# A change to a kernel

A Trainium2 kernel in Tile. Each change is traced through the code before it is run; then its result is given, and at the end why.

## The inputs

From the reference program:

~~~python
D_MODEL = 1024
BATCH = 1
SEQ = 1024
DEPTH = 2
DEC_BATCH = 1
DEC_SEQ = 64
PAST_LEN = 128
CHUNK = 64
N_META = 16
N_MIXERS = 2
N_GDN_LAYERS = (DEPTH + 1) // 2
N_RWKV_LAYERS = DEPTH // 2
EPS = 1e-6
D_FF = -(-8 * D_MODEL // (3 * 256)) * 256
GDN_HEADS = 8
GDN_DK = 128
GDN_DV = 128
GDN_KDIM = GDN_HEADS * GDN_DK
GDN_VDIM = GDN_HEADS * GDN_DV
GDN_QKV = 2 * GDN_KDIM + GDN_VDIM
GDN_IN = GDN_QKV + GDN_VDIM + 2 * GDN_HEADS
CONV_W = 4
RWKV_N = 64
RWKV_HEADS = D_MODEL // RWKV_N
D_DECAY_LORA = max(32, int(round(1.8 * D_MODEL ** 0.5 / 32)) * 32)
D_AAA_LORA = max(32, int(round(1.8 * D_MODEL ** 0.5 / 32)) * 32)
D_GATE_LORA = max(32, int(round(0.6 * D_MODEL ** 0.8 / 32)) * 32)
N_MU = 6
GN_EPS = 64e-5
kernel_name = 'hybrid_gdn_rwkv7_stream_step'
_first_inputs = setup_inputs
_narrow_inputs = setup_inputs
~~~

The reference program's inputs, by name, type and shape:

~~~text
x_prompt: float32 [1, 1024, 1024]
x_sample: float32 [1, 64, 1024]
cache_gdn_conv: float32 [1, 1, 3, 3072]
state_gdn: float32 [1, 1, 8, 128, 128]
cache_rwkv_shift: float32 [1, 1, 1, 1024]
state_rwkv: float32 [1, 1, 16, 64, 64]
meta_tokens: float32 [16, 1024]
norm_mix: float32 [2, 1024]
norm_ffn: float32 [2, 1024]
norm_final: float32 [1024]
gdn_w_in: float32 [1, 1024, 4112]
gdn_conv_w: float32 [1, 4, 3072]
gdn_a_log: float32 [1, 8]
gdn_dt_bias: float32 [1, 8]
gdn_o_norm: float32 [1, 128]
gdn_w_out: float32 [1, 1024, 1024]
rwkv_mu: float32 [1, 6, 1024]
rwkv_w0: float32 [1, 1024]
rwkv_w1: float32 [1, 1024, 64]
rwkv_w2: float32 [1, 64, 1024]
rwkv_a0: float32 [1, 1024]
rwkv_a1: float32 [1, 1024, 64]
rwkv_a2: float32 [1, 64, 1024]
rwkv_g1: float32 [1, 1024, 160]
rwkv_g2: float32 [1, 160, 1024]
rwkv_k_k: float32 [1, 1024]
rwkv_k_a: float32 [1, 1024]
rwkv_r_k: float32 [1, 16, 64]
rwkv_w_r: float32 [1, 1024, 1024]
rwkv_w_k: float32 [1, 1024, 1024]
rwkv_w_v: float32 [1, 1024, 1024]
rwkv_w_o: float32 [1, 1024, 1024]
rwkv_ln_w: float32 [1, 1024]
rwkv_ln_b: float32 [1, 1024]
ffn_w_gate: float32 [2, 1024, 2816]
ffn_w_up: float32 [2, 1024, 2816]
ffn_w_down: float32 [2, 2816, 1024]
~~~

## The kernel

This version passes the check below. Parts that the changes do not touch are left out, as marked.

~~~python
import math
from contextlib import ExitStack
import concourse.bass as bass
import concourse.tile as tile
from concourse import mybir
from concourse.masks import make_identity
from concourse._compat import with_exitstack
F32 = mybir.dt.float32
F32R = mybir.dt.float32r
AF = mybir.ActivationFunctionType
ALU = mybir.AluOpType
PSUM = bass.MemoryType.PSUM
DRAM = bass.MemoryType.DRAM
P = 128
D = 1024
KT = 8
T = 1104
LEAD = 16
SEQ = 1024
DEC = 64
SPL = LEAD + SEQ
FF = 2816
# ... lines 23 to 28 stand in the diff
    nc = tc.nc
    ins = dict(zip(_INS, aps))
    outs = aps[len(_INS):len(_INS) + len(_OUTS)]
    (y_prompt, y_sample, p_conv, p_gst, p_shift, p_rst, s_conv, s_gst, s_shift, s_rst) = outs
    _n = [0]
    def uid(s):
        _n[0] += 1
        return f"{s}{_n[0]}"
    cp = ctx.enter_context(tc.tile_pool(name="cp", bufs=1))
    wp = None
    def set_wp(es, raw, wb):
        nonlocal wp
        wp = es.enter_context(tc.tile_pool(name=uid("wp"), bufs=wb, reuse_waits="tile"))
        rawb[0] = raw
# ... lines 43 to 49 left out
    def psA():
        return pp.tile([P, 512], F32, tag="A", bufs=pb["A"], name=uid("psA"))
    def psB():
        return pp.tile([P, 512], F32, tag="B", bufs=pb["B"], name=uid("psB"))
    def psC():
        return pp.tile([P, 512], F32, tag="C", bufs=pb["C"], name=uid("psC"))
    ident = cp.tile([P, P], F32, name="ident")
    make_identity(nc, ident)
# ... lines 58 to 68 left out
    def lnexp_tables():
        nc_pre = tc.keep_in_program_order(nc.scalar.preload_act_table_set("natural_log_exp_and_others"))
        return tc.issue_after(nc_pre.ins)
    def pool(es, name, bufs=1, **kw):
        return es.enter_context(tc.tile_pool(name=uid(name), bufs=bufs, reuse_waits="tile", **kw))
# ... lines 74 to 76 left out
    def wunit(src):
        a = src.shape[1] if len(src.shape) == 3 else 1
        raw = wp.tile([P, D], F32, tag="raw", bufs=rawb[0], name=uid("raw"))
        dst = raw.rearrange("p (a b) -> p a b", a=a) if a > 1 else raw
        nc.sync.dma_start(dst, src)
        h = wp.tile([P, KT, P], F32R, tag="wh", name=uid("wh"))
        l = wp.tile([P, KT, P], F32R, tag="wl", name=uid("wl"))
# ... lines 84 to 87 left out
    def mm3(ps, w, x, ks, n, first=True, last=True):
# ... lines 89 to 95 left out
    with ExitStack() as es:
        set_ps(es, C=1)
        pst = pool(es, "pst")
        st = pst.tile([40, P], F32, name="st")
        nc.sync.dma_start(st[0:16], ins["norm_mix"].rearrange("l (k p) -> (l k) p", p=P))
        nc.sync.dma_start(st[16:32], ins["norm_ffn"].rearrange("l (k p) -> (l k) p", p=P))
        nc.sync.dma_start(st[32:40], ins["norm_final"].rearrange("(k p) -> k p", p=P))
        ps = psC()
        nc.tensor.transpose(ps[:, :40], st, ident[:40, :40])
        nc.vector.tensor_copy(par, ps[:, :40])
    g_mix = [par[:, 0:8], par[:, 8:16]]
    g_ffn = [par[:, 16:24], par[:, 24:32]]
    g_fin = par[:, 32:40]
    def load_x(xT, done=()):
        with ExitStack() as es:
            xi = pool(es, "xi", 4)
            for i in range(9):
                t = xi.tile([P, D], F32, tag="xi", name=uid("xi"))
                if i == 0:
                    nc.sync.dma_start(t[0:16], ins["meta_tokens"])
                    nc.sync.dma_start(t[16:128], ins["x_prompt"][0, 0:112])
                    rows = P
                elif i < 8:
                    nc.sync.dma_start(t, ins["x_prompt"][0, 128 * i - 16:128 * i + 112])
                    rows = P
                else:
                    nc.sync.dma_start(t[0:16], ins["x_prompt"][0, 1008:1024])
                    nc.sync.dma_start(t[16:80], ins["x_sample"][0])
                    rows = 80
                for q in range(2):
                    ps = psB()
                    v = ps.rearrange("p (a b) -> p a b", a=4)
                    for j in range(4):
                        k = 4 * q + j
                        nc.tensor.transpose(v[:, j, :rows], t[:rows, k * P:(k + 1) * P], ident[:rows, :rows])
                    dst = xT[:, 4 * q:4 * q + 4, i * P:i * P + rows]
                    if q:
                        nc.scalar.copy(dst, v[:, :, :rows])
                    else:
                        nc.vector.tensor_copy(dst, v[:, :, :rows])
                if i % 3 == 2 and done:
                    done(i // 3)
    def rms(tp, xs, n):
        ps = psC()
        for q in range(2):
            sq = tp.tile([P, 4, 384], F32, tag="sq", bufs=2, name=uid("sq"))
            nc.scalar.activation(sq[:, :, :n], xs[:, 4 * q:4 * q + 4], AF.Square)
            for j in range(4):
                nc.tensor.matmul(ps[:, :n], ones_d, sq[:, j, :n], start=q + j == 0, stop=q * j == 3)
        r = tp.tile([P, 384], F32, tag="rs", bufs=2, name=uid("rs"))
        nc.scalar.activation(r[:, :n], ps[:, :n], AF.Ln, bias=eps_t)
        nc.scalar.activation(r[:, :n], r[:, :n], AF.Exp, scale=-0.5)
        return r
    def norm_split(tp, hp, xT, gam, c0, n):
        xs = xT[:, :, c0:c0 + n]
        r = rms(tp, xs, n)
        h = hp.tile([P, KT, n], F32R, tag=f"hnh{c0}", bufs=1, name=uid("hnh"))
        l = hp.tile([P, KT, n], F32R, tag=f"hnl{c0}", bufs=1, name=uid("hnl"))
        for q in range(4):
            y = tp.tile([P, 2, 384], F32, tag="hy", bufs=2, name=uid("hy"))
            for j in range(2):
                k = 2 * q + j
# ... lines 158 to 171 stand in the diff
            hp = pool(es, f"hn{layer}", 1)
            tp = pool(es, f"ff{layer}", 2)
            hn = [None] * len(pieces)
            es2 = ExitStack()
            np_ = pool(es2, f"nt{layer}", 2)
            for grp in range(11):
                hid = []
                for gi, (c0, n) in enumerate(pieces):
                    hid.append((tp.tile([P, 2, 384], F32R, tag="hh", bufs=4, name=uid("hh")),
                                tp.tile([P, 2, 384], F32R, tag="hl", bufs=4, name=uid("hl"))))
                for f in range(2):
                    c = (2 * grp + f) * P
                    ug, uu = colunit(wg, c), colunit(wu, c)
                    if grp + f == 0:
                        with lnexp_tables():
                            hn = [norm_split(np_, hp, xT, g_ffn[layer], c0, n) for c0, n in pieces]
                        es2.close()
                    for gi, (c0, n) in enumerate(pieces):
                        pg, pu = psA(), psA()
                        mm3(pg[:, :n], ug, hn[gi], range(KT), n)
                        mm3(pu[:, :n], uu, hn[gi], range(KT), n)
# ... lines 193 to 199 left out
                for gi, (c0, n) in enumerate(pieces):
                    for m in range(KT):
# ... lines 202 to 206 left out
                        nc.vector.tensor_tensor(xT[:, m, c0:c0 + n], xT[:, m, c0:c0 + n], pd[:, :n], ALU.add)
                    if grp == 10 and fin and gi:
                        fin(fp, xT, gi - 1)
                if grp == 10 and fin:
                    fin(fp, xT, len(pieces) - 1)
    def final(tp, xT, gi):
        c0, n = LIVE[gi]
        xs = xT[:, :, c0:c0 + n]
        with lnexp_tables():
            r = rms(tp, xs, n)
        blocks = []
        t0 = 0
        while t0 < n:
            c = c0 + t0
            w = min(P, n - t0)
            if c < SPL:
                w = min(w, SPL - c)
            blocks.append((t0, c, w, tp.tile([P, D], F32, tag="fo", bufs=4, name=uid("fo"))))
            t0 += w
        for q in range(2):
            yt = tp.tile([P, 4, 384], F32, tag="sq", bufs=2, name=uid("fy"))
            for j in range(4):
                k = 4 * q + j
                nc.vector.scalar_tensor_tensor(yt[:, j, :n], xs[:, k], g_fin[:, k:k + 1], r[:, :n], ALU.mult, ALU.mult)
            for t0, c, w, o in blocks:
                ps = psA()
                for j in range(4):
                    nc.tensor.transpose(ps[:w, j * P:(j + 1) * P], yt[:, j, t0:t0 + w], ident)
                nc.scalar.copy(o[:w, 512 * q:512 * q + 512], ps[:w])
        for t0, c, w, o in blocks:
            dst = y_prompt[0, c - LEAD:c - LEAD + w] if c < SPL else y_sample[0, c - SPL:c - SPL + w]
            nc.sync.dma_start(dst, o[:w])
    def weave(*gens):
        st = [[0, n, q] for n, q in gens]
        while st:
            s = min(st, key=lambda e: e[0] / e[1])
            s[0] += 1
            try:
                next(s[2])
            except StopIteration:
                st.remove(s)
    def then(*gens):
        for q in gens:
            yield from q
    def base_inverse(tp, d, beta, res):
        a = tp.tile([P, 32, 32], F32, tag="b32a", bufs=1, name=uid("b32a"))
        nc.vector.transpose(a.rearrange("p i j -> p (i j)"), d.rearrange("p n i -> p i n"))
        if beta is not None:
# ... lines 255 to 258 left out
        for j in range(31):
# ... lines 260 to 265 left out
            if j % 2:
                yield
# ... lines 268 to 272 left out
        yield
    def gdn(hn, dr):
        w_in = ins["gdn_w_in"][0]
        with ExitStack() as es:
# ... lines 277 to 303 left out
            with ExitStack() as es2:
# ... lines 305 to 316 left out
                raw = wp.tile([P, D], F32, tag="raw", bufs=rawb[0], name=uid("raw"))
# ... lines 318 to 321 left out
                wh = wp.tile([P, KT, P], F32R, tag="wh", name=uid("wh"))
# ... lines 323 to 352 left out
                G = qr[0:8]
# ... lines 354 to 391 left out
            def conv_silu(s, h):
                f = s * 8 + h
                prev = None
                for g, n, ps in proj(f * P):
                    if g == 0:
                        pre = pre0[f % 2]
                        nc.scalar.copy(pre[:, 51:387], ps[:, :336])
                        L = 384
                    else:
                        pre = tp.tile([P, 390], F32, tag="pre", bufs=2, name=uid("pre"))
# ... lines 402 to 454 left out
                    at = tp.tile([P, 9, P], F32, tag="at", bufs=3, name=uid("at"))
# ... lines 456 to 577 left out
    def gdn_chain(dr, dx, xT):
        egl = gkeep[:, 0:80].rearrange("p (a b) -> p a b", b=10)
        onorm = gkeep[:, 80:81]
        w_out = ins["gdn_w_out"][0]
        with ExitStack() as es:
            tp = pool(es, "gch", 2)
            ss = tp.tile([P, 8, P], F32, tag="ss", bufs=1, name="gss")
            nc.sync.dma_start(ss, ins["state_gdn"][0, 0].rearrange("h k v -> k h v"))
            S_ = [None, None]
            for g, (c0, n) in enumerate(FULL):
                yh = tp.tile([P, KT, 384], F32R, tag="yh", name=uid("gyh"))
                yl = tp.tile([P, KT, 384], F32R, tag="yl", name=uid("gyl"))
                for w in range(3 * g, 3 * g + 3):
                    t = {}
                    for k in ("VB", "TT", "KN", "KD", "QK", "QG", "SZ"):
# ... lines 593 to 595 left out
                        nc.sync.dma_start(t[k], dr[k][w])
                    for hf in range(2):
# ... lines 598 to 602 left out
                        else:
                            ps = psA()
                            pv = ps.rearrange("p (h c) -> p h c", c=P)
                            for j, h in enumerate(hs):
# ... lines 607 to 612 left out
                            for j, h in enumerate(hs):
                                nc.vector.scalar_tensor_tensor(pw[:, j], pv[:, j], dqc[:, w, h:h + 1], t["VB"][:, h],
                                                               ALU.mult, ALU.add)
                        ps = psA()
                        pv = ps.rearrange("p (h c) -> p h c", c=P)
                        for j, h in enumerate(hs):
# ... lines 619 to 621 left out
                        if w < 8:
                            ps = psA()
                            pv = ps.rearrange("p (h c) -> p h c", c=P)
                            for j, h in enumerate(hs):
# ... lines 626 to 629 left out
                            else:
                                for j, h in enumerate(hs):
                                    nc.vector.scalar_tensor_tensor(s2[:, j], S[:, j], egl[:, h, w:w + 1], pv[:, j],
                                                                   ALU.mult, ALU.add)
                            S_[hf] = s2
                        else:
                            for i, dst in enumerate((p_gst, s_gst)):
# ... lines 637 to 639 left out
                                for j, h in enumerate(hs):
                                    nc.tensor.matmul(pv[:, j], t["KD"][r, h], vn[r, j], start=True, stop=True)
                                s2 = tp.tile([P, 4, P], F32, tag=f"S{hf}", name=uid("S"))
                                for j, h in enumerate(hs):
                                    nc.vector.scalar_tensor_tensor(s2[:, j], ss[:, h] if i else S[:, j],
                                                                   egl[:, h, 8 + i:9 + i], pv[:, j], ALU.mult, ALU.add)
                                nc.sync.dma_start(dst[0, 0, hsl].rearrange("h k v -> k h v"), s2)
                        po = psB()
                        ov = po.rearrange("p (h c) -> p h c", c=P)
                        for j, h in enumerate(hs):
# ... lines 650 to 657 left out
                        ps = psC()
# ... lines 659 to 667 left out
                nc.sync.dma_start(xT[:, :, c0:c0 + n], dx[:, :, c0:c0 + n])
                oproj(w_out, (yh[:, :, 384 - n:], yl[:, :, 384 - n:]), xT, c0, n)
    def oproj(w, hl, xT, c0, n):
        for m in range(KT):
            u = colunit(w, m * P)
            ps = psC()
            mm3(ps[:, :n], u, hl, range(KT), n)
            nc.vector.tensor_tensor(xT[:, m, c0:c0 + n], xT[:, m, c0:c0 + n], ps[:, :n], ALU.add)
    def outproj(w, dy, xT, pieces):
        with ExitStack() as es:
            tp = pool(es, "op", 2)
            for g, (c0, n) in enumerate(pieces):
                y = tp.tile([P, KT, 384], F32, tag="oy", bufs=1, name=uid("oy"))
                nc.sync.dma_start(y[:, :, :n], dy[:, :, g * 384 + 384 - n:(g + 1) * 384].rearrange("f p c -> p f c"))
                h = tp.tile([P, KT, 384], F32R, tag="oh", name=uid("oh"))
                l = tp.tile([P, KT, 384], F32R, tag="ol", name=uid("ol"))
                for q in range(4):
                    split(h[:, 2 * q:2 * q + 2, :n], l[:, 2 * q:2 * q + 2, :n], y[:, 2 * q:2 * q + 2, :n])
                oproj(w, (h, l), xT, c0, n)
    def rwkv_consts(rc):
        c = {}
        st = rc.tile([112, P], F32, name="rst")
        rows = [("rwkv_mu", 48)] + [(k, 8) for k in ("rwkv_w0", "rwkv_a0", "rwkv_k_k", "rwkv_k_a", "rwkv_r_k",
                                                     "rwkv_ln_w", "rwkv_ln_b", "cache_rwkv_shift")]
        o = 0
        for k, m in rows:
            a = ins[k][0]
            if k == "rwkv_mu":
# ... lines 696 to 698 left out
            elif k == "cache_rwkv_shift":
                a = a[0].rearrange("o (k p) -> (o k) p", p=P)
            else:
                a = a.rearrange("(k p) -> k p", p=P)
            nc.sync.dma_start(st[o:o + m], a)
            c[k] = o
            o += m
        prm = rc.tile([P, 112], F32, name="prm")
        ps = psB()
# ... lines 708 to 749 stand in the diff
            omu = rp.tile([P, 48], F32, name="omu")
            o = pc["rwkv_mu"]
            nc.vector.tensor_scalar(omu, prm[:, o:o + 48], -1.0, 1.0, ALU.mult, ALU.add)
            ka1 = rp.tile([P, 8], F32, name="ka1")
            o = pc["rwkv_k_a"]
            nc.vector.tensor_scalar(ka1, prm[:, o:o + 8], -1.0, 1.0, ALU.mult, ALU.add)
            bd1 = rp.tile([P, P], F32, name="bd1")
            nc.gpsimd.memset(bd1, 0.0)
# ... lines 758 to 761 left out
            nc.gpsimd.memset(sm[:, :, 0:1], 0.0)
            ev0 = [rp.tile([P, 384], F32, name=f"ev0{i}") for i in range(2)]
            for i in range(2):
                nc.gpsimd.memset(ev0[i][:, 0:48], 0.0)
            mp = pool(es, "rm", 2)
            cnt = [0, 0, 0]
            def mix(s, g, tg):
                tp, tag, w = tg
# ... lines 770 to 786 stand in the diff
                if name == "SW":
                    i = 2 if g else 1
                    e = (sv1 if g else sv0)[cnt[i] % 2]
                    cnt[i] += 1
                    if g == 0:
                        nc.scalar.activation(e[:, 0, 49:65], ps[:, 0:16], func, bias=bias)
                        nc.scalar.activation(e[:, 1:6, 1:65], ps[:, 16:n].rearrange("p (c t) -> p c t", t=64), func, bias=bias)
                    else:
                        nc.scalar.activation(e[:, :, 1:65], ps[:, :n].rearrange("p (c t) -> p c t", t=64), func, bias=bias)
                    nc.sync.dma_start(dr["SW"][f, :, 6 * g:6 * g + 6], e)
                else:
                    if g == 0:
                        e = ev0[cnt[0] % 2]
                        cnt[0] += 1
                    else:
                        e = mp.tile([P, 384], F32, tag="ev", name=uid("ev"))
                    if func == AF.Copy:
                        nc.scalar.copy(e[:, 384 - n:], ps[:, :n])
# ... lines 805 to 822 stand in the diff
                def rep(src, nrep):
                    raw = wp.tile([P, D], F32, tag="raw", bufs=rawb[0], name=uid("raw"))
                    m = src.shape[2]
                    for i in range(nrep):
                        nc.sync.dma_start(raw.rearrange("p (k c) -> p k c", k=KT)[:, :, i * m:(i + 1) * m], src)
                    h = wp.tile([P, KT, P], F32R, tag="wh", name=uid("wh"))
                    l = wp.tile([P, KT, P], F32R, tag="wl", name=uid("wl"))
# ... lines 830 to 832 left out
                    raw = wp.tile([P, D], F32, tag="raw", bufs=rawb[0], name=uid("raw"))
# ... lines 834 to 838 left out
                hid = [lp.tile([P, T], F32R, tag=f"hid{i}", bufs=1, name=uid("hid")) for i in range(1 if R == 64 else 3)]
                for g, (c0, n) in enumerate(FULL):
                    m = mix(s, g, (lp, "lm", 384))
                    c = slice(c0, c0 + n)
                    for ui, u in enumerate(us):
                        ps = psA()
                        mm3(ps[:, :n], u, m, range(KT), n)
                        t = lp.tile([P, 384], F32, tag="lt", bufs=1, name=uid("lt"))
                        if func == AF.Copy:
# ... lines 848 to 861 left out
                    yield
                if R == 64:
                    raw = rep2(w2, 2)
                    h = wp.tile([P, KT, P], F32R, tag="wh", name=uid("wh"))
                    l = wp.tile([P, KT, P], F32R, tag="wl", name=uid("wl"))
                    split(h.rearrange("p a b -> p (a b)"), l.rearrange("p a b -> p (a b)"), raw)
                    terms = [(h, hid[0]), (l, hid[0])]
                else:
                    h, l = wunit(w2[0:128])
                    raw = rep2(w2[128:160], 4)
                    h2 = wp.tile([P, KT, P], F32R, tag="wh", name=uid("wh"))
                    hf = h2.rearrange("p a b -> p (a b)")
                    nc.scalar.copy(hf, raw)
                    nc.vector.tensor_tensor(hf[64:128], raw[64:128], hf[64:128].bitcast(F32), ALU.subtract)
                    terms = [(h, hid[0]), (h, hid[1]), (l, hid[0]), (h2, hid[2])]
                for f in range(8):
                    for g, (c0, n) in enumerate(FULL):
                        ps = psA()
# ... lines 880 to 888 stand in the diff
                sv1 = [lp.tile([P, 6, 65], F32, tag=f"sv1{i}", bufs=1, name=f"sv1{i}") for i in range(2)]
# ... lines 890 to 905 stand in the diff
            for t in kk0 + k20:
                nc.gpsimd.memset(t[:, 0:48], 0.0)
            def tmp(tag, shape=None):
                return tp.tile(shape or [P, 384], F32, tag=tag, name=uid(tag))
            def load(tag, k, f, g):
                t = tmp(tag)
                nc.sync.dma_start(t, dr[k][f, :, g * 384:(g + 1) * 384])
# ... lines 913 to 915 left out
            def post_k(ps, n, g, f):
                o = 384 - n
                A = load("l0", "A", f, g)
                sw = tmp("sw", [P, 390])
                nc.sync.dma_start(sw, dr["SW"][f, :, 6 * g:6 * g + 6].rearrange("p a b -> p (a b)"))
                sq = tmp("sq")
                nc.scalar.activation(sq[:, :n], ps[:, :n], AF.Square, scale=col("rwkv_k_k", f))
                pn = psC()
# ... lines 924 to 927 left out
                nc.vector.scalar_tensor_tensor(kk[:, o:], ps[:, :n], col("rwkv_k_k", f), sq[:, :n], ALU.mult, ALU.mult)
                nc.scalar.activation(k2[:, o:], A[:, o:], AF.Identity, scale=col("rwkv_k_a", f), bias=ka1[:, f:f + 1])
                nc.vector.tensor_tensor(k2[:, o:], k2[:, o:], ps[:, :n], ALU.mult)
                nc.vector.tensor_tensor(A, A, kk, ALU.mult)
                l = sw.rearrange("p (c t) -> p c t", t=65)
                nc.vector.tensor_tensor_scan(sw, sm.rearrange("p a b -> p (a b)"), sw, 0.0, ALU.mult, ALU.add)
# ... lines 934 to 937 left out
                nc.gpsimd.tensor_copy(plb[:, f, 6 * g:6 * g + 6], c3(pq)[:, :, 63])
                cs = slice(g * 384, (g + 1) * 384)
                nc.sync.dma_start(dr["PQ"][f, :, cs], pq)
                nc.vector.tensor_tensor(pe, kk, pe, ALU.mult)
                nc.sync.dma_start(dr["KR"][0, f, :, cs], pe)
                bh, kh = tmp("bh"), tmp("kh")
                nc.vector.tensor_tensor(bh, A, pi, ALU.mult)
                nc.sync.dma_start(dr["BK"][0, f, :, cs], bh)
                nc.vector.tensor_tensor(kh, k2, pi, ALU.mult)
                nc.sync.dma_start(dr["BK"][1, f, :, cs], kh)
            def post_r(ps, n, g, f):
                o = 384 - n
                cs = slice(g * 384, (g + 1) * 384)
                pq, kh, V = load("pq", "PQ", f, g), tmp("kh"), load("l0", "V", f, g)
                nc.sync.dma_start(kh, dr["BK"][1, f, :, cs])
                rt = kk0[f % 2] if g == 0 else tmp("kk")
                nc.vector.tensor_tensor(rt[:, o:], ps[:, :n], pq[:, o:], ALU.mult)
                nc.sync.dma_start(dr["KR"][1, f, :, cs], rt)
                rb = tmp("k2")
                nc.vector.scalar_tensor_tensor(rb, rt, col("rwkv_r_k", f), kh, ALU.mult, ALU.mult)
                pn = psC()
                nc.tensor.matmul(pn[:, :384], bd1, rb, start=True, stop=True)
# ... lines 960 to 965 stand in the diff
                for _ in dense(0, ins["rwkv_w_r"][0], post_r):
                    pass
    def rwkv_b(col, plb, dr):
        HR = (slice(0, 64), slice(64, 128))
        w_o = ins["rwkv_w_o"][0]
        with ExitStack() as es:
            set_wp(es, 2, 1)
# ... lines 973 to 979 left out
            nc.vector.tensor_tensor(cen, ident, bd64, ALU.subtract)
            mk = one([P, 2, 64], "rmk")
            nc.gpsimd.memset(mk, 1.0)
            for r in HR:
                for i, op in enumerate((ALU.is_gt, ALU.is_ge)):
# ... lines 985 to 998 left out
            nc.sync.dma_start(sst, ins["state_rwkv"][0, 0].rearrange("(f q) i j -> (q i) f j", q=2))
            ps = psB()
            for f in range(8):
                for r in HR:
                    nc.tensor.matmul(ps[r, f * 64:f * 64 + 64], sst[r, f], ident[r, r], start=True, stop=True)
            nc.scalar.copy(ss.rearrange("p f v -> p (f v)"), ps)
            def grams(g, hf, B):
                at = B["at"] = tp.tile([P, 24, 64], F32, tag="at", name=uid("at"))
                cs = slice(g * 384, g * 384 + 384)
                for ff in range(4):
# ... lines 1009 to 1011 left out
                    nc.sync.dma_start(b1, dr["BK"][0, f, :, cs])
                    nc.sync.dma_start(k1, dr["KR"][0, f, :, cs])
# ... lines 1014 to 1019 left out
                    yield
            def build(g, hf, half, B):
                cs = slice(g * 384 + 192 * half, g * 384 + 192 * half + 192)
                W = B["W"][half] = tp.tile([P, 2, 3, 4, 64], F32, tag="W", bufs=3, name=uid("W"))
                for ff in range(4):
# ... lines 1025 to 1030 left out
                    V = tp.tile([P, 192], F32, tag="V", bufs=2, name=uid("V"))
                    for q, r in enumerate(HR):
                        for a in range(2):
                            nc.sync.dma_start(bk[r, :, a ^ q], dr["BK"][a, f, r, cs].rearrange("p (c t) -> p c t", t=64))
                    for q, r in enumerate(HR):
                        nc.sync.dma_start(kb[r, q], dr["KR"][:, f, r, cs].rearrange("a p c -> p a c"))
                    nc.sync.dma_start(V, dr["V"][f, :, cs])
                    pt = [psB(), psB()]
                    pg = [p[:, :384].rearrange("p (c a t) -> p c a t", a=2, t=64) for p in pt]
                    for i in range(3):
                        c = slice(64 * i, 64 * i + 64)
                        for q, r in enumerate(HR):
                            nc.tensor.matmul(pg[q][r, i, 1], bk[r, i, q], kb[r, q, 1, c], start=True, stop=True)
                        for q, r in enumerate(HR):
                            nc.tensor.matmul(pg[q][HR[1 - q], i], bk[r, i, 1 - q], kb[r, q, :, c], start=True, stop=True)
                    for q, r in enumerate(HR):
# ... lines 1047 to 1049 left out
                    yield
                    pt = psB()
                    v = pt[:, :384].rearrange("p (c n) -> p c n", n=128)
                    for i in range(3):
                        for a in range(2):
                            nc.tensor.matmul(v[HR[a], i], bk[:, i, a], ident, start=True, stop=True)
                    nc.scalar.copy(bt, v)
                    yield
                    ps = psB()
                    for i in range(3):
                        c = slice(64 * i, 64 * i + 64)
                        for q, r in enumerate(HR):
                            nc.tensor.matmul(ps[HR[1 - q], c], V[:, c], ident[:, r], start=True, stop=True)
# ... lines 1063 to 1065 left out
                    yield
            def inverse(i, B):
# ... lines 1068 to 1072 left out
                yield
# ... lines 1074 to 1078 left out
                for j in range(31):
# ... lines 1080 to 1085 left out
                    if j % 2:
                        yield
                tt = tp.tile([P, 32, 32], F32, tag="b32b", bufs=1, name=uid("b32tt"))
                nc.vector.transpose(tt.rearrange("p n i -> p i n"), t)
                yield
                tn = tp.tile([P, 32, 32], F32, tag="b32a", bufs=1, name=uid("b32tn"))
                nc.vector.transpose(tn.rearrange("p n k -> p k n"), t.rearrange("p i k -> p k i"))
                yield
# ... lines 1094 to 1129 left out
            def chain(i, g, hf, B, half):
# ... lines 1131 to 1137 left out
                for cc in range(3):
# ... lines 1139 to 1154 left out
                    for ff in range(4):
                        for q, r in enumerate(HR):
                            nc.tensor.matmul(py[r, ff], W[:, q, cc, ff], us[ff][0][:, q, 1, t], start=ff == 0, stop=False)
                    yield
# ... lines 1159 to 1162 left out
                    nc.scalar.mul(W[0:64, 0, cc], pv[0:64], -1.0)
                    nc.vector.tensor_scalar_mul(W[64:128, 1, cc], pv[64:128], -1.0)
                    yield
                    pv = psv()
                    for ff in range(4):
                        for q, r in enumerate(HR):
# ... lines 1169 to 1171 left out
                    if c < 5 and (g, c) != (2, 4):
                        W2 = B["W"][(c + 1) // 3]
                        for q, r in enumerate(HR):
                            nc.vector.tensor_tensor(W2[r, q, (c + 1) % 3], tmp[r], sd[r], ALU.add)
                    else:
                        nc.vector.tensor_tensor(Sk[hf], tmp, sd, ALU.add)
                        if g == 2:
                            put_state(Sk[hf], hf, s_rst if c == 5 else p_rst)
                    yield
                    for ff in range(4):
                        for q, r in enumerate(HR):
                            nc.tensor.matmul(py[r, ff], W[r, q, cc, ff], us[ff][1][r, cc], start=False, stop=ff == 3)
                    nc.scalar.copy(ysb[:, :, cc], py)
                    yield
            def tail(g, hf, B):
# ... lines 1187 to 1190 left out
                for ff in range(4):
                    f = 4 * hf + ff
                    bv = tp.tile([P, 384], F32, tag="lbv", bufs=2, name=uid("lbv"))
                    nc.sync.dma_start(bv[:, :n], dr["BV"][f, :, cs])
                    gt = tp.tile([P, 384], F32, tag="lgt", bufs=2, name=uid("lgt"))
                    nc.sync.dma_start(gt[:, :n], dr["GT"][f, :, cs])
                    pc_ = psC()
# ... lines 1198 to 1203 left out
                    yield
                    ps = psC()
# ... lines 1206 to 1209 left out
                    nc.vector.scalar_tensor_tensor(rs, pc_[:, :n], col("rwkv_ln_w", f), rs, ALU.mult, ALU.mult)
                    nc.vector.scalar_tensor_tensor(rs, rs, col("rwkv_ln_b", f), bv[:, :n], ALU.add, ALU.add)
                    nc.vector.tensor_tensor(rs, rs, gt[:, :n], ALU.mult)
                    split(yy[0][:, ff, :n], yy[1][:, ff, :n], rs)
                    yield
                c0 = LIVE[g][0]
                for mp in range(4):
                    u = wunit(w_o[512 * hf:512 * hf + 512, 256 * mp:256 * mp + 256].rearrange("(k p) c -> p k c", p=P))
                    wv = [t.rearrange("p (k m) c -> p k m c", m=2) for t in u]
                    for mm in range(2):
                        m = 2 * mp + mm
                        xt = tp.tile([P, 384], F32, tag="xt", bufs=4, name=uid("xt"))
                        nc.sync.dma_start(xt[:, :n], dr["X"][:, m, c0:c0 + n])
                        ps = psC()
                        mm3(ps[:, :n], (wv[0][:, :, mm], wv[1][:, :, mm]), yy, range(4), n)
                        nc.vector.tensor_tensor(xt[:, :n], xt[:, :n], ps[:, :n], ALU.add)
                        nc.sync.dma_start(dr["X"][:, m, c0:c0 + n], xt[:, :n])
                        yield
            def then(*gens):
                for q in gens:
                    yield from q
            def weave(*gens):
                st = [[0, n, q] for n, q in gens]
                while st:
                    s = min(st, key=lambda e: e[0] / e[1])
                    s[0] += 1
                    try:
                        next(s[2])
                    except StopIteration:
                        st.remove(s)
            def upto(n, q):
                for _ in range(n):
                    next(q)
                    yield
# ... lines 1244 to 1246 left out
            Bs = [batch() for _ in seq]
            def build2(i):
                return then(build(*seq[i], 0, Bs[i]), build(*seq[i], 1, Bs[i]))
            weave((4, grams(*seq[0], Bs[0])))
            weave((24, build2(0)), (23, inverse(0, Bs[0])), (4, grams(*seq[1], Bs[1])))
            done = None
            for i, (g, hf) in enumerate(seq):
                gens = [(CH, then(chain(i, g, hf, Bs[i], 0), chain(i, g, hf, Bs[i], 1)))]
# ... lines 1255 to 1260 left out
                weave(*gens)
                done = tail(g, hf, Bs[i])
            for _ in done:
                pass
    gkeep = cp.tile([P, 81], F32, name="gkeep")
    dqc = cp.tile([P, 9, 8], F32, name="dqc")
    dp_ = ctx.enter_context(tc.tile_pool(name="dp", bufs=1, space=DRAM))
    dx = dp_.tile([P, KT, T], F32, name="dx")
    if "gdn" in stages:
        dr = {k: dp_.tile([9, P, 8, P], F32, name="d" + k) for k in ("KN", "VB", "KD", "QG", "TT", "QK", "SZ")}
        dr["G"] = dp_.tile([8, 1152], F32, name="dG")
        with ExitStack() as es:
            set_ps(es, A=3, B=3, C=2)
            set_wp(es, 3, 3)
            hp = pool(es, "hnG")
            with ExitStack() as es2:
                xp0 = pool(es2, "xp0")
                np_ = pool(es2, "nt", 2)
                xT = xp0.tile([P, KT, T], F32, name="xT0")
                load_x(xT)
                nc.sync.dma_start(dx, xT)
                with lnexp_tables():
                    hn = [norm_split(np_, hp, xT, g_mix[0], c0, n) for c0, n in FULL]
            with lnexp_tables():
                gdn(hn, dr)
    rc = pool(ctx, "rc")
    with ExitStack() as es:
        set_ps(es, B=1)
# ... lines 1289 to 1295 stand in the diff
            set_wp(es, 2, 2)
            with lnexp_tables():
                gdn_chain(dr, dx, xT)
        if dbg and "x1" in dbg:
            nc.sync.dma_start(dbg["x1"], xT)
    else:
        with ExitStack() as es:
            set_ps(es, B=3)
            load_x(xT)
    with ExitStack() as es:
        set_ps(es, A=4, B=3, C=1)
        set_wp(es, 3, 3)
        if "ffn0" in stages:
            ffn(0, xT, FULL)
    if dbg and "x" in dbg:
        nc.sync.dma_start(dbg["x"], xT)
    if "rwkv" in stages:
        rs_ = {k: dp_.tile([8, P, 1152], F32, name="r" + k) for k in ("V", "GT", "BV")}
# ... lines 1314 to 1320 stand in the diff
        xs_.close()
    with ExitStack() as es:
        xq = pool(es, "xq")
        set_ps(es, A=4, B=3, C=1)
        set_wp(es, 3, 3)
        xT = xq.tile([P, KT, T], F32, name="xT2")
        for c0, n in LIVE:
            nc.sync.dma_start(xT[:, :, c0:c0 + n], dx[:, :, c0:c0 + n])
        if "rwkv" in stages:
            pass
        if dbg and "x3" in dbg:
            nc.sync.dma_start(dbg["x3"][:, :, 16:], xT[:, :, 16:])
        if "ffn1" in stages:
            ffn(1, xT, LIVE, final)
        else:
            fp = pool(es, "fin", 2)
            for gi in range(3):
                final(fp, xT, gi)
_INS = ['x_prompt', 'x_sample', 'cache_gdn_conv', 'state_gdn', 'cache_rwkv_shift', 'state_rwkv', 'meta_tokens',
        'norm_mix', 'norm_ffn', 'norm_final', 'gdn_w_in', 'gdn_conv_w', 'gdn_a_log', 'gdn_dt_bias', 'gdn_o_norm',
        'gdn_w_out', 'rwkv_mu', 'rwkv_w0', 'rwkv_w1', 'rwkv_w2', 'rwkv_a0', 'rwkv_a1', 'rwkv_a2', 'rwkv_g1',
        'rwkv_g2', 'rwkv_k_k', 'rwkv_k_a', 'rwkv_r_k', 'rwkv_w_r', 'rwkv_w_k', 'rwkv_w_v', 'rwkv_w_o', 'rwkv_ln_w',
# ... lines 1343 to 1347 left out
def kernel(**inputs):
# ... lines 1349 to 1359 left out
    for i, (shape, dtype) in enumerate(_OUTS):
# ... lines 1361 to 1366 left out
~~~

## The check

Each version is built for the chip and then run in the instruction-level simulator with its race detector on. The run must end, and the outputs must be finite and agree with the reference within bounds. A version can fail by a data race, a semaphore race, a deadlock, NaN or inf, wrong values, a read of memory that it has not written, or a refusal by the build. The simulator fills memory that was never written with NaN and refuses most reads of bytes that still belong to an earlier tile. Tile gives a tile its slot at its first write; tiles of one tag take their slots in the order in which the code first writes them, while other ready work may be reordered; a deadlock over slots is found when the kernel is built.

## Change 1, to the kernel above

~~~diff
--- before.py
+++ after.py
@@ -23,6 +23,7 @@
 EPS = 1e-6
 FULL = [(0, 336), (336, 384), (720, 384)]
 LIVE = [(16, 320), (336, 384), (720, 384)]
+LD = 15
 CH, BU, GR, TA = 28, 24, 4, 16
 @with_exitstack
 def tile_trunk(ctx, tc, *aps, stages=("gdn", "ffn0", "rwkv", "ffn1"), dbg=None):
@@ -158,14 +159,6 @@
                 nc.vector.scalar_tensor_tensor(y[:, j, :n], xs[:, k], gam[:, k:k + 1], r[:, :n], ALU.mult, ALU.mult)
             split(h[:, 2 * q:2 * q + 2, :n], l[:, 2 * q:2 * q + 2, :n], y[:, :, :n])
         return h, l
-    def norm_pad(tp, hnp, xT, gam, c0, n):
-        xs = xT[:, :, c0:c0 + n]
-        r = rms(tp, xs, n)
-        segs = [(0, n, c0 + 1)] if c0 + n <= SPL else [(0, SPL - c0, c0 + 1), (SPL - c0, n, SPL + 2)]
-        for k in range(KT):
-            for a, b, o in segs:
-                nc.vector.scalar_tensor_tensor(hnp[:, k, o:o + b - a], xs[:, k, a:b], gam[:, k:k + 1], r[:, a:b],
-                                               ALU.mult, ALU.mult)
     def ffn(layer, xT, pieces, fin=None):
         wg, wu, wd = ins["ffn_w_gate"][layer], ins["ffn_w_up"][layer], ins["ffn_w_down"][layer]
         with ExitStack() as es:
@@ -708,42 +701,34 @@
         nc.tensor.transpose(ps[:, :112], st, ident[:112, :112])
         nc.vector.tensor_copy(prm, ps[:, :112])
         return lambda k, f: prm[:, c[k] + f:c[k] + f + 1], prm, c
-    def rwkv(xT, xs_, dx, dr, rc, col, prm, pc):
+    def rwkv(hnp, xs_, dx, dr, rc, col, prm, pc):
         dr["A"] = dp_.tile([8, P, 1152], F32, name="rA")
         dr["PQ"] = dp_.tile([8, P, 1152], F32, name="rPQ")
         dr["SW"] = dp_.tile([8, P, 18, 65], F32, name="rSW")
         plb = rc.tile([P, 8, 18], F32, name="plb")
         with ExitStack() as es:
-            hq = pool(es, "hq", side="right")
-            hnp = hq.tile([P, KT, 1106], F32, name="hnp")
             set_ps(es, A=5, B=1, C=2)
-            nc.gpsimd.memset(hnp[:, :, 0:1], 0.0)
-            o = pc["cache_rwkv_shift"]
-            nc.gpsimd.tensor_copy(hnp[:, :, SPL + 1], prm[:, o:o + 8])
-            with ExitStack() as es2:
-                np_ = pool(es2, "nt2", 2)
+            set_wp(es, 2, 4)
+            xT = hnp[:, :, 1:T + 1]
+            es2 = ExitStack()
+            np_ = pool(es2, "nt2", 2, side="right")
+            def pre(g):
+                c0, n = FULL[g]
+                nc.sync.dma_start(dx[:, :, c0:c0 + n], xT[:, :, c0:c0 + n])
                 with lnexp_tables():
-                    for c0, n in FULL:
-                        nc.sync.dma_start(dx[:, :, c0:c0 + n], xT[:, :, c0:c0 + n])
-                        norm_pad(np_, hnp, xT, g_mix[1], c0, n)
-            xs_.close()
-            with ExitStack() as es2:
-                sho = pool(es2, "sho")
-                for i, (dst, c) in enumerate(((p_shift, SPL), (s_shift, T + 1))):
-                    t8 = sho.tile([P, 8], F32, name=f"t8{i}")
-                    nc.vector.tensor_copy(t8, hnp[:, :, c])
-                    ps = psC()
-                    nc.tensor.transpose(ps[:8, :P], t8, ident)
-                    o8 = sho.tile([8, P], F32, name=f"o8{i}")
-                    nc.vector.tensor_copy(o8, ps[:8, :P])
-                    nc.sync.dma_start(dst[0, 0].rearrange("o (k p) -> (o k) p", p=P), o8)
-            set_wp(es, 3, 3)
-            rwkv_a(hnp, col, prm, pc, plb, dr)
+                    xs = xT[:, :, c0:c0 + n]
+                    r = rms(np_, xs, n)
+                    for k in range(KT):
+                        nc.vector.scalar_tensor_tensor(xs[:, k], xs[:, k], g_mix[1][:, k:k + 1], r[:, :n], ALU.mult, ALU.mult)
+                if g == 2:
+                    es2.close()
+            rwkv_a(hnp, col, prm, pc, plb, dr, pre)
+        xs_.close()
         with ExitStack() as es:
             set_ps(es, A=3, B=3, C=2)
             with lnexp_tables():
                 rwkv_b(col, plb, dr)
-    def rwkv_a(hnp, col, prm, pc, plb, dr):
+    def rwkv_a(hnp, col, prm, pc, plb, dr, pre):
         C = math.exp(-0.5)
         with ExitStack() as es:
             rp = pool(es, "ra0")
@@ -770,17 +755,21 @@
                 c0, n = FULL[g]
                 h = tp.tile([P, KT, w or n], F32R, tag=tag + "h", bufs=1, name=uid("mxh"))
                 l = tp.tile([P, KT, w or n], F32R, tag=tag + "l", bufs=1, name=uid("mxl"))
-                segs = [(0, n, c0 + 1)] if c0 + n <= SPL else [(0, SPL - c0, c0 + 1), (SPL - c0, n, SPL + 2)]
+                m = SPL - c0
+                segs = [(0, n)] if m >= n else [(0, m), (m + 1, n)]
+                o = pc["cache_rwkv_shift"]
                 for q in range(4):
                     d = mp.tile([P, 2, 384], F32, tag="md", name=uid("md"))
                     for j in range(2):
                         k = 2 * q + j
-                        for a, b, o in segs:
-                            nc.scalar.mul(d[:, j, a:b], hnp[:, k, o - 1:o - 1 + b - a], col("rwkv_mu", s * 8 + k))
-                        for a, b, o in segs:
-                            nc.vector.scalar_tensor_tensor(d[:, j, a:b], hnp[:, k, o:o + b - a],
-                                                           omu[:, s * 8 + k:s * 8 + k + 1], d[:, j, a:b],
-                                                           ALU.mult, ALU.add)
+                        mu = col("rwkv_mu", s * 8 + k)
+                        for a, b in segs:
+                            nc.scalar.mul(d[:, j, a:b], hnp[:, k, c0 + a:c0 + b], mu)
+                        if m < n:
+                            nc.gpsimd.tensor_tensor(d[:, j, m:m + 1], prm[:, o + k:o + k + 1], mu, ALU.mult)
+                        nc.vector.scalar_tensor_tensor(d[:, j, :n], hnp[:, k, c0 + 1:c0 + 1 + n],
+                                                       omu[:, s * 8 + k:s * 8 + k + 1], d[:, j, :n],
+                                                       ALU.mult, ALU.add)
                     split(h[:, 2 * q:2 * q + 2, :n], l[:, 2 * q:2 * q + 2, :n], d[:, :, :n])
                 return h, l
             def store(ps, n, g, f, name, func=AF.Copy, bias=0.0):
@@ -805,18 +794,21 @@
                     else:
                         nc.scalar.activation(e[:, 384 - n:], ps[:, :n], func, bias=bias)
                     nc.sync.dma_start(dr[name][f, :, g * 384:(g + 1) * 384], e)
-            def dense(s, w, post):
-                m = [mix(s, g, (mp, f"mx{g}", 0)) for g in range(3)]
-                yield
-                for fs in [(f,) for f in range(6)] + [(6, 7)]:
+            def dense(s, w, post, pre=None):
+                m = [None] * 3
+                for fs in [(0, 1, 2), (3,), (4,), (5,)] + ([(6,), (7,)] if pre else [(6, 7)]):
                     us = [colunit(w, f * P) for f in fs]
                     for g in range(3):
                         n = FULL[g][1]
+                        if m[g] is None:
+                            if pre:
+                                pre(g)
+                            m[g] = mix(s, g, (mp, f"mx{g}", 0))
                         for f, u in zip(fs, us):
                             ps = psA()
                             mm3(ps[:, :n], u, m[g], range(KT), n)
                             post(ps, n, g, f)
-                    yield
+                            yield
             def lora(lp, s, w1, w2, name, func, func2, bias):
                 R = w1.shape[1]
                 w1v = w1.rearrange("(k p) c -> p k c", p=P)
@@ -880,9 +872,10 @@
                         for i, (w, x) in enumerate(terms):
                             nc.tensor.matmul(ps[:, :n], w[:, f], x[:, c0:c0 + n], start=i == 0, stop=i == len(terms) - 1)
                         store(ps, n, g, f, name, func2, col(bias, f) if bias else 0.0)
-                yield
-            d = dense(3, ins["rwkv_w_v"][0], lambda ps, n, g, f: store(ps, n, g, f, "V"))
-            next(d)
+                    yield
+            d = dense(3, ins["rwkv_w_v"][0], lambda ps, n, g, f: store(ps, n, g, f, "V"), pre)
+            for _ in range(9):
+                next(d)
             with ExitStack() as es2:
                 lp = pool(es2, "rl", 2)
                 sv0 = [lp.tile([P, 6, 65], F32, tag=f"sv0{i}", bufs=1, name=f"sv0{i}") for i in range(2)]
@@ -890,16 +883,10 @@
                 for i in range(2):
                     nc.gpsimd.memset(sv0[i], 0.0)
                     nc.gpsimd.memset(sv1[i], 0.0)
-                i = 0
-                for a in ((1, ins["rwkv_w1"][0], ins["rwkv_w2"][0], "SW", AF.Tanh, AF.Sigmoid, "rwkv_w0"),
-                          (4, ins["rwkv_a1"][0], ins["rwkv_a2"][0], "A", AF.Copy, AF.Sigmoid, "rwkv_a0"),
-                          (5, ins["rwkv_g1"][0], ins["rwkv_g2"][0], "GT", AF.Sigmoid, AF.Copy, None)):
-                    for _ in lora(lp, *a):
-                        i += 1
-                        if i % 2 == 0:
-                            next(d, None)
-                for _ in d:
-                    pass
+                weave((LD, d), (33, then(*[lora(lp, *a) for a in (
+                    (1, ins["rwkv_w1"][0], ins["rwkv_w2"][0], "SW", AF.Tanh, AF.Sigmoid, "rwkv_w0"),
+                    (4, ins["rwkv_a1"][0], ins["rwkv_a2"][0], "A", AF.Copy, AF.Sigmoid, "rwkv_a0"),
+                    (5, ins["rwkv_g1"][0], ins["rwkv_g2"][0], "GT", AF.Sigmoid, AF.Copy, None))])))
             tp = pool(es, "rk", 2)
             kk0 = [tp.tile([P, 384], F32, tag=f"kk0{i}", bufs=1, name=f"kk0{i}") for i in range(2)]
             k20 = [tp.tile([P, 384], F32, tag=f"k20{i}", bufs=1, name=f"k20{i}") for i in range(2)]
@@ -960,6 +947,14 @@
                 bv = tmp("bh")
                 nc.vector.tensor_tensor(bv, pn[:, :384], V, ALU.mult)
                 nc.sync.dma_start(dr["BV"][f, :, cs], bv)
+            for i, (dst, c) in enumerate(((p_shift, SPL), (s_shift, T))):
+                t8 = tp.tile([P, 8], F32, tag="t8", bufs=1, name=f"t8{i}")
+                nc.vector.tensor_copy(t8, hnp[:, :, c])
+                ps = psC()
+                nc.tensor.transpose(ps[:8, :P], t8, ident)
+                o8 = tp.tile([8, P], F32, tag="o8", bufs=1, name=f"o8{i}")
+                nc.vector.tensor_copy(o8, ps[:8, :P])
+                nc.sync.dma_start(dst[0, 0].rearrange("o (k p) -> (o k) p", p=P), o8)
             with lnexp_tables():
                 for _ in dense(2, ins["rwkv_w_k"][0], post_k):
                     pass
@@ -1289,7 +1284,9 @@
         col, prm, pc = rwkv_consts(rc)
     xs_ = ExitStack()
     xp = pool(xs_, "xp")
-    xT = xp.tile([P, KT, T], F32, name="xT")
+    xfull = xp.tile([P, KT, T + 1], F32, name="xT")
+    nc.gpsimd.memset(xfull[:, :, 0:1], 0.0)
+    xT = xfull[:, :, 1:T + 1]
     if "gdn" in stages:
         with ExitStack() as es:
             set_ps(es, A=4, B=2, C=2)
@@ -1314,7 +1311,7 @@
         for k in ("KR", "BK"):
             rs_[k] = dp_.tile([2, 8, P, 1152], F32, name="r" + k)
         rs_["X"] = dx
-        rwkv(xT, xs_, dx, rs_, rc, col, prm, pc)
+        rwkv(xfull, xs_, dx, rs_, rc, col, prm, pc)
     else:
         for c0, n in FULL:
             nc.sync.dma_start(dx[:, :, c0:c0 + n], xT[:, :, c0:c0 + n])
~~~

### Trace

1. Hunks in order.
 - `LD = 15`: a weave weight.
 - `norm_pad` is deleted.
 - `rwkv` takes `hnp` (the `xfull` tile). The `hq` and `sho` pools go, `set_wp` becomes `(es, 2, 4)`, pool `nt2` sits on the right side, `pre(g)` saves a piece to `dx` and normalises it in place, and `xs_.close()` moves after `rwkv_a`.
 - `mix`: new segments, one GpSimd product for the cached column, one full-width VectorE operation.
 - `dense`: lazy `m[g]`, call of `pre`, a yield per (g, f).
 - `lora`: the last yield moves into the `f` loop. The driver becomes `next(d)` nine times, then `weave`.
 - Shift outputs move before the `dense(2, ...)` call, with tags `t8`, `o8`.
 - `xfull` is [P, 8, 1105], column 0 zeroed, and `xT` is columns 1 to 1104.

2. Column mapping. Token t now stands in column t+1. `xT = xfull[:, :, 1:T + 1]` has 1104 columns, and `FULL` covers 0..335, 336..719 and 720..1103, so the DMA from `dx` in `gdn_chain` writes all of them. Column 0 is written by `nc.gpsimd.memset(xfull[:, :, 0:1], 0.0)`, and no later write through `xT` reaches it. Every fp32 start is a multiple of 4 bytes. No column of `hnp` is unwritten.

3. `mix` by hand. `m = SPL - c0` is 1040 for g=0, 704 for g=1, 320 for g=2.
 - g=0: `segs = [(0, 336)]`; the previous-token read is columns 0..335, the zero and tokens 0..334; the current read is columns 1..336.
 - g=1: columns 336..719 are tokens 335..718.
 - g=2: `[(0, 320), (321, 384)]`. Columns 720..1039 are tokens 719..1038; columns 1041..1103 are tokens 1040..1102. Entry 320 is token 1040, the first sample token, whose predecessor must be the cached shift.
 `nc.gpsimd.tensor_tensor(d[:, j, m:m + 1], prm[:, o + k:o + k + 1], mu, ALU.mult)` supplies that entry. All three operands are [128, 1] fp32 in SBUF, legal for GpSimd. `prm` is filled by `rwkv_consts`, with `o` the row offset of `cache_rwkv_shift`. The full-width operation then finds all 384 entries of `d` written, by ScalarE or GpSimd into disjoint columns of one tile, and Tile waits on both. The values equal those of the old layout.

4. Does normalising in place destroy a value still needed? `pre(g)` first runs `nc.sync.dma_start(dx[:, :, c0:c0 + n], xT[:, :, c0:c0 + n])`, then `rms` reads `xs`, then eight operations overwrite `xs[:, k]` with exactly aligned input and output. Tile's access history orders the overwrites behind the DMA read and the Square reads. `rms` of piece g+1 reads only its own columns, which `pre(g)` left raw. `mix` of g reads one column of piece g-1, already normalised, and none of piece g+1. So `pre(0), mix(0), pre(1), mix(1), pre(2), mix(2)` is a sound order. Later mixes for s = 1, 4, 5, 2, 0 find everything normalised. The residual comes from `dx` through `rs_["X"]`, which holds the raw values.

5. Are all three `pre` calls made before `lora` reads `hnp`? With `pre` given, the first group is `(0, 1, 2)`, three g times three f, nine yields. `for _ in range(9): next(d)` stops at the yield of g=2, f=2, after `pre(2)` and `mix(2)`. The rest is (3), (4), (5), (6), (7), three yields each, 15, which agrees with `LD`. `lora` yields 3 + 8 = 11, times three is 33. `weave` runs both until StopIteration, so no part of V is dropped. `weave` and `then` are defined in `tile_trunk` ahead of this call; the ones in `rwkv_b` are local to it.

6. Slots of `wh`, `wl` (4) and `raw` (2). The first group holds three units, the group (3,) takes the fourth. In the weave `dense` holds one unit; `lora` holds at most two (`h` and `h2`, or presumably two first-layer units). Three live plus one being written fit four. Over the eight yields of a second layer `dense` advances about 8·15/33 = 3.6 steps, so at most two new units start, and even in strict rotation `h`, `h2` and two dense units make four. `raw` is consumed at once by its split. Tags `mx0..2` have one buffer each, but the next `dense` writes them only after `d` is exhausted. No cyclic wait appears.

7. `store` under the new interleaving. `sv0` and `sv1` are used only for `SW`, after they exist; the V stores before that use `ev0` and `ev`. The parity counters are global and the tiles are tracked. The padding columns, zeroed once, are never overwritten since every write goes to `384 - n:`. Closed.

8. Pools. `nt2` stands on the right and closes in `pre(2)` while left pools `ra0` and `rm` are open. The old code closed `xp` on the left while `hq`, opened later on the right, stayed open, so the sides are separate stacks. `xs_.close()` now follows the exit of `es`, so `xp` is on top of the left side by then. PSUM stays 5+1+2 = 8 banks; `rms` and the shift transposes use `psC`, with two slots and immediate evacuation.

9. Space at the `rl` pool, bytes per partition. xfull 35360. wp 10·4096 = 40960. `rm`: mixes 2·35328 = 70656, `md` 6144, `ev` 3072, sum 79872. `ra0`: 192+32+512+3072, and `sm` 1560 if it is [P, 6, 65]: 5368. `rl`: `lm` 24576, `hid` 13248, `lt` 1536, `sv` 6240, sum 45600. Printed constants of `cp` and `rc` about 3340. Total about 210500, against the about 208 KiB that the Trainium skill's SBUF page gives as usable. The margin is about 2.3 KiB, and the change adds 4064 here (wp +4096, hnp −32). Tiles in left-out lines of `lora` or `cp` could consume it; none can be counted. During `pre`, `nt2` costs 12288 + 3072 = 15360, less than `rl`, which opens only after it closes. The `rk` pool gains 544 bytes and is smaller than `rl`. The printed sum fits, with an unproved remainder.

10. Shift outputs. `hnp[:, :, SPL]` is token 1039 and `hnp[:, :, T]` is token 1103, the last of prompt and sample. Both are normalised by then. `t8` and `o8` have one slot each; the second write waits for the first transpose and the first output DMA, neither of which depends on the second. Right values.

11. Activation tables. `pre` wraps its Ln and Exp in `lnexp_tables()` without a yield inside, so the `issue_after` block does not leak into `lora`. Between pieces ScalarE runs only scale and copy work, which the Trainium skill's ScalarE page lists as filler present in every set. Closed.

12. Weighing. No indexing, ordering or slot fault was found. The riskiest new access is the in-place normalisation of `xs[:, k]` in the residual buffer; it is closed by the save to `dx` preceding it in `pre` and by `pre(g)` coming just ahead of `mix` for g. The remaining doubt is the SBUF margin of step 9. The forecast is a pass, with a build refusal for space as the only visible alternative.

Verdict before the run: it passes the check (chance of passing: 82 in 100).

### Result

The version passed the check.

## Why change 1 passed

A near version deadlocked:

~~~text
DeadlockException: Deadlock detected!
Tile mxh2561_16617 (needed by I-16624, InstTensorCopy from kernel.py::76) is waiting for a slot of tag 'lmh' of pool 'rl2383' (bufs=1); all of that tag's slots are held by mxh2551_16528.
Tile md2565_16633 (needed by I-16634, InstActivation from kernel.py::767) is waiting for a slot of tag 'md' of pool 'rm2328' (bufs=2); all of that tag's slots are held by md2563_16619, md2564_16626.
Tile wh2546_16521 (needed by I-16523, InstTensorCopy from kernel.py::76) is waiting for a slot of tag 'wh' of pool 'wp2325' (bufs=3); all of that tag's slots are held by wh2525_16412, wh2528_16418, wh2543_16512.
[cut]
~~~

From that version to this one:

~~~diff
--- before.py
+++ after.py
@@ -709,5 +709,5 @@
         with ExitStack() as es:
             set_ps(es, A=5, B=1, C=2)
-            set_wp(es, 3, 3)
+            set_wp(es, 2, 4)
             xT = hnp[:, :, 1:T + 1]
             es2 = ExitStack()
@@ -797,5 +797,5 @@
             def dense(s, w, post, pre=None):
                 m = [None] * 3
-                for fs in [(0, 1, 2), (3,), (4,), (5,), (6, 7)]:
+                for fs in [(0, 1, 2), (3,), (4,), (5,)] + ([(6,), (7,)] if pre else [(6, 7)]):
                     us = [colunit(w, f * P) for f in fs]
                     for g in range(3):
~~~

The rule comes from the check and the message: tiles of one tag take slots in code order, and a slot frees only after its tile's last use.

The tightest place is tag `wh`, since `weave` interleaves `dense` with `lora`, both drawing on `wp`. `dense` now yields inside `for f, u in zip(fs, us)`, so its units stay live across `lora` code.

The near version had `set_wp(es, 3, 3)` and the group `(6, 7)`. By the weights of `weave` that group starts in the tenth of 15 `dense` steps, with 20 of 33 `lora` steps done, and its two units are still live when the third `lora` starts, in `lora` step 23. Its message shows `wh2546_16521` waiting while `wh2525_16412`, `wh2528_16418` and `wh2543_16512` hold all three. Likely the first two are units 6 and 7 and the last the gate's first unit: two and two, with three slots. Later matmuls that would free 6 and 7 come behind `lora`'s in the code. The `lmh` and `md` waits look like consequences; the message is cut.

In this version `([(6,), (7,)] if pre else [(6, 7)])` keeps one `dense` unit at a time within the weave, and `set_wp(es, 2, 4)` gives four slots, so one plus two fits. Whether either edit alone suffices was not run. `(6, 7)` remains for the later `dense` calls without `pre`, which are not woven with `lora`.

On a chip. No chip run of this version is shown, and a pass in the simulator leaves that open.

The trace in hindsight. The forecast was right. Step 6 decided it: at most one `dense` unit and two `lora` units live, one more being written, four slots. Its two first-layer units were presumed, resting on left-out lines; the near version's message agrees with that.

Step 7 is false in "every write goes to `384 - n:`": `sv0` is written at `e[:, 0, 49:65]` and `e[:, 1:6, 1:65]`, `sv1` at `e[:, :, 1:65]`. The zeroed columns still stay untouched.

The build and run settle the space doubt of step 9, whose sum of 210500 bytes recounts correctly but left unseen tiles out. They also settle that the four slots suffice for the build.

To carry over. When two generators sharing a tile tag are woven and a yield moves inside a loop, count the tiles each keeps live across its yields and compare the sum with the tag's slots at the point where both peak.
